# A change to a kernel

A Trainium2 kernel in raw Bass. Each change is traced through the code before it is run; then its result is given, and at the end why.

## The inputs

From the reference program:

~~~python
D_MODEL = 2048
BATCH = 1
SEQ = 256
DEPTH = 1
Q_BLOCK = 128
ROPE_THETA = 10000.0
NORM_EPS = 1e-6
MLA_HEADS = 8
MLA_NOPE_DIM = 128
MLA_ROPE_DIM = 64
MLA_V_DIM = 128
MLA_Q_LORA = 512
MLA_KV_LORA = 256
MLA_OUT = MLA_HEADS * MLA_V_DIM
DIFF_HEADS = 4
DIFF_HEAD_DIM = 128
DIFF_V_DIM = 2 * DIFF_HEAD_DIM
DIFF_W = DIFF_HEADS * 2 * DIFF_HEAD_DIM
DIFF_OUT = DIFF_HEADS * DIFF_V_DIM
MIX_WIDTH = MLA_OUT + DIFF_OUT
IN_SPLITS = (MLA_Q_LORA, MLA_KV_LORA, MLA_ROPE_DIM, DIFF_W, DIFF_W, DIFF_W)
IN_WIDTH = sum(IN_SPLITS)
MEM_TOKENS = 256
X_HEADS = 4
X_HEAD_DIM = 128
X_WIDTH = X_HEADS * X_HEAD_DIM
FFN_HIDDEN = int(math.ceil(8 * D_MODEL / 3 / 256) * 256)
PLE_DIM = 256
HEAD_DIM = 128
ATTN_HEADS = 8
RET_HEADS = 8
ATTN_WIDTH = ATTN_HEADS * HEAD_DIM
RET_WIDTH = RET_HEADS * HEAD_DIM
MIX_WIDTH_2 = ATTN_WIDTH + RET_WIDTH
IN_COLS = 3 * ATTN_WIDTH + 4 * RET_WIDTH
D_FF = -(-(8 * D_MODEL) // (3 * 256)) * 256
MOBA_BLOCK = 256
MOBA_TOPK = 3
MOBA_Q_CHUNK = 32
def setup_inputs(seed=0):
    out = dict(first_inputs(seed))
    for name, value in second_inputs(seed + 1).items():
        if name != "x":
            out[name + "_2"] = value
    return out
def setup_inputs(seed=0):
    import zlib
    import numpy as np
    out = dict(_drawn_inputs(seed))
    spreads = {}
    factors = {'g_q_lat': 8.0,
     'g_kv_lat': 8.0,
     'g_diff_sub': 3.783,
     'g_xattn': 8.0,
     'g_mem': 8.0,
     'g_ffn': 3.384,
     'q_norm_2': 8.0,
     'k_norm_2': 8.0,
     'g_ret_2': 2.997,
     'g_ple_2': 22.25,
     'b_ple_gate_2': 200.0}
    for name, (base, spread) in spreads.items():
        noise = np.random.default_rng([zlib.crc32(name.encode()), seed]).standard_normal(out[name].shape)
        drawn = base * np.exp(spread * noise) if base else spread * noise
        out[name] = __import__('jax').numpy.asarray(drawn.astype(out[name].dtype))
    for name, factor in factors.items():
        out[name] = (out[name] * factor).astype(out[name].dtype)
    return out
~~~

## The kernel

This version passes the check below. Parts that the changes do not touch are left out, as marked.

~~~python
from contextlib import ExitStack, contextmanager
import numpy as np
import concourse.bass as bass
from concourse import mybir
F32 = mybir.dt.float32
F32R = mybir.dt.float32r
I32 = mybir.dt.int32
ALU = mybir.AluOpType
ACT = mybir.ActivationFunctionType
AX = mybir.AxisListType
P = 128
T = 256
TT = T // P
D = 2048
KC = D // P
CB = 4
NB = CB * P
UK = 2
UE = UK * NB
RING = 4
MLA_H, NOPE, ROPE, Q_LAT, KV_LAT = 8, 128, 64, 512, 256
# ... lines 22 to 32 left out
BCOLS = CB * T
NBD = D // NB
# ... lines 35 to 67 left out
    def add(self, n=1):
        self.fixed += n
        return self.value()
# ... lines 71 to 109 left out
def two_blocks(nc: bass.Bass, stream, mem_in, mem_tok, x_in, x_tok, p_in, decay_in, vectors, rows_in,
               head_rows, consts, tables, positions, out):
    with ExitStack() as ctx:
        def sb(name, shape, dt=F32):
            return ctx.enter_context(nc.sbuf_tensor(name, shape, dt))
        def sem(name):
            return ctx.enter_context(nc.semaphore(name))
# ... lines 117 to 120 left out
        norm_hi = sb("norm_hi", [P, KC * T], F32R)
        norm_lo = sb("norm_lo", [P, KC * T], F32R)
        mix_hi = sb("mix_hi", [P, KC * T], F32R)
        mix_lo = sb("mix_lo", [P, KC * T], F32R)
        heads = sb("heads", [P, 14 * BCOLS])
        tmp_a = sb("tmp_a", [P, BCOLS])
        tmp_b = sb("tmp_b", [P, BCOLS])
        tmp_c = sb("tmp_c", [P, BCOLS])
        tmp_d = sb("tmp_d", [P, BCOLS])
# ... lines 130 to 144 left out
        pt = ctx.enter_context(nc.psum_tensor("pt", [P, 2, 2 * T], F32))
# ... lines 146 to 161 left out
        w_hi_ready = sem("w_hi_ready")
        raw_read = sem("raw_read")
        w_used = sem("w_used")
        block_taken = sem("block_taken")
        block_turned = sem("block_turned")
# ... lines 167 to 172 stand in the diff
        squares_ready = sem("squares_ready")
        sums_done = sem("sums_done")
        root_ready = sem("root_ready")
        hi_ready = sem("hi_ready")
        kept_scaled = sem("kept_scaled")
# ... lines 178 to 199 left out
        def chunks(t, first, n=CB):
            return t[:, first * T:(first + n) * T]
        def block_of(t, b):
            return t[:, bass.ds(b * BCOLS, BCOLS)]
        def x_of(b):
            return x[:, :].rearrange("p (t d) -> p t d", t=TT)[:, :, b * NB:(b + 1) * NB]
        def tile_of(t, i):
            return t[:, i * NB:(i + 1) * NB]
        def by_tile(ap):
            return ap.rearrange("p (t n) -> p t n", t=TT)
# ... lines 210 to 227 left out
        def probs_of(n):
            kind, h = JOBS[n]
            if kind == "diff":
                return (tmp_b, tmp_d)[n % 2]
            if kind == "cross":
                return (tmp_a, tmp_b)[h // 2][:, h % 2 * 2 * T:(h % 2 + 1) * 2 * T]
# ... lines 234 to 240 left out
        both_pt = pt[:, :, :].rearrange("p a b -> p (a b)")
# ... lines 242 to 246 left out
        AQ, AK, AV, RQ, RK, RV, RG = 0, 8, 16, 24, 32, 40, 48
        PP = 0
        NU = KC // UK
# ... lines 250 to 252 left out
        TURN_AT = 1
# ... lines 254 to 289 left out
        def _(pool):
# ... lines 291 to 301 left out
            for part in range(2):
                pool.wait_ge(squares_ready, NBD + part * (2 + NBD // 2))
                pool.dma_start(x[:, half:], mem_tok[:, part * half:(part + 1) * half]).then_inc(mem_tok_landed, 16)
# ... lines 305 to 313 left out
            for half in range(2):
                pool.wait_ge(scores_done, N_MOBA + 4 * (half + 1))
                for i, first in enumerate((AQ, AK)):
                    pool.dma_start(chunks(heads, first + half * CB), block_of(decay_in, 2 * i + half))                        .then_inc(decay_landed[half], 16)
# ... lines 318 to 321 left out
        def _(pe):
            units, blocks, operands, evicts, rotated = (Tally() for _ in range(5))
            job = [0]
            norm, mix = (norm_hi, norm_lo), (mix_hi, mix_lo)
            def one_block(n_units, act, k0=0, token_major=False, need=None, mid=None, width=NB, per=UK,
                          by_tile=False, part=None, back=0):
                mids = mid or {}
                act_hi, act_lo = act
                part = part or range(n_units)
# ... lines 331 to 387 left out
            def turns_read():
                if operands.fixed:
                    pe.wait_ge(operand_ready, operands.value())
                if evicts.fixed:
                    pe.wait_ge(heads_ready, evicts.fixed)
            def turn(src, ready=None, n=CB, split=True, kept=False):
# ... lines 394 to 400 left out
                last.then_inc(block_turned, 1)
                operands.add(int(split))
# ... lines 403 to 405 left out
            def turn_hidden():
                turn(of_block(tmp_b))
            def turn_x(b):
                return lambda: turn(lambda c, t: x_of(b)[:, t, c * P:(c + 1) * P])
            def turn_final(b):
                return lambda: turn(of_block(block_of(heads, Y // CB + b)), (final_ready, b + 1))
            def turn_rotated():
                turn(of_block(tmp_a), (rope_ready, rotated.add()), split=False, kept=True)
# ... lines 414 to 418 left out
            def turn_ret(half):
                def src(c, t):
                    at = (RQ + 4 * half + c) * T + t * P
                    return heads[:, at:at + P]
                turn(src, (kept_scaled, 2 + half + 1))
            def turn_keys():
                turn(of_block(chunks(heads, XK)), (keys_scaled, 1), split=False, kept=True)
            def operand_need(base):
                return lambda ki: (operand_ready, base + ki * UK // CB + 1)
            def residual(n_units, act, need=None, first=None, turned=turn_x, first_need=None):
                for b in range(NBD):
                    mid = {TURN_AT: turned(b - 1)} if b else first
                    one_block(n_units, act, token_major=True, need=need if b else first_need or need, mid=mid)
            def output(need, mids):
                early, late = range(NU // 2), range(NU // 2, NU)
# ... lines 434 to 443 stand in the diff
                              mid={TURN_AT: turn_x(NBD - 1)} if g == 0 else None)
                    one_block(NU, norm, token_major=True)
                    base = operands.fixed
                    with turns(pe, n - 1, {units: 2 * NU, blocks: 2, operands: 1}):
                        one_block(NU, norm, token_major=True)
                        one_block(NU, norm, token_major=True)
                        operands.add()
                    down = operand_need(base)
                    nd = n * CB // UK
                    for b in range(NBD):
                        one_block(nd, mix, token_major=True, need=down,
                                  mid={TURN_AT: turn_hidden} if b == 0 and n < CB else None)
                    if n == CB:
                        operands.add()
                    if g == len(GROUPS) - 1:
                        operands.add(NBD - 1)
            def scores(n):
# ... lines 461 to 471 left out
                if kind == "ret":
                    for kk in range(TT):
                        last = pe.matmul(dst[:, kk * (T + P):(kk + 1) * T],
                                         heads[:, (RK + h) * T + kk * P:(RK + h) * T + (kk + 1) * P],
                                         heads[:, (RQ + h) * T + kk * P:(RQ + h + 1) * T],
# ... lines 477 to 548 left out
            one_block(NU, mix, token_major=True, need=lambda ki: (operand_ready, ki + 1 if ki < 2 else ki // 2 + 2))
            one_block(NU, mix, token_major=True)
            one_block(NU, norm, token_major=True, need=operand_need(NBD + 1))
            operands.add(2 * NBD + 1)
            one_block(U_KV, norm, token_major=True, width=KV_W, per=KV_K,
                      mid={2: lambda: turn(of_block(tmp_a), (block_taken, 3))})
            lat = Q_LAT // P // UK
            one_block(lat, mix, need=lambda ki: (operand_ready, 2 * NBD + 2))
            one_block(lat, mix, mid={0: lambda: turn(of_block(tmp_b), (block_taken, 4), n=3, kept=True)})
            for i in range(4):
                one_block(1, mix, k0=CB, token_major=i >= 2, need=lambda ki: (operand_ready, 2 * NBD + 3))
            one_block(lat, mix, token_major=True)
            def whole(mid, act=norm):
                one_block(NU, act, token_major=True, mid=mid)
            whole({1: turn_rotated, 3: lambda: (scores(0), scores(1)), 7: lambda: (transposes(0), transposes(1))})
            for n in range(2, MLA_H, 2):
                whole({3: lambda: (scores(n), scores(n + 1), values(n - 2), values(n - 1)),
# ... lines 566 to 568 left out
            whole({2: lambda: (scores(n), values(n - 2), values(n - 1)), 5: lambda: scores(n + 1)})
            whole({1: lambda: (scores(n + 2), transposes(n), transposes(n + 1)),
                   4: lambda: (scores(n + 3), values(n), values(n + 1))})
            pe.wait_ge(head_split, MLA_H)
            base = operands.fixed
# ... lines 574 to 576 left out
            one_block(NU, norm, need=operand_need(base + 2), mid={TURN_AT: turn_x(NBD - 1)})
            attend(N_CROSS, X_H)
            need = operand_need(operands.fixed)
            residual(CB // UK, mix, need=lambda ki: (head_split, MLA_H + UK * (ki + 1)))
            mlp(need)
            need = operand_need(operands.fixed - (NBD - 1))
            assert blocks.fixed + 1 == B_AQ
            one_block(NU, norm, token_major=True, need=need, mid={TURN_AT: turn_final(NBD - 1)})
            for b in range(4):
                whole({})
            whole({})
            n = N_MOBA
            whole({3: lambda: (scores(n), scores(n + 1)), 7: lambda: (transposes(n), transposes(n + 1))})
            for n in range(N_MOBA + 2, N_RET, 2):
                whole({3: lambda: (scores(n), scores(n + 1), values(n - 2), values(n - 1)),
                       7: lambda: (transposes(n), transposes(n + 1))})
            n = N_RET
            whole({2: lambda: (values(n - 2), values(n - 1))})
            for n in range(N_RET, len(JOBS), 4):
# ... lines 596 to 602 stand in the diff
            mlp(operand_need(base + 2))
            base = operands.fixed - (NBD - 1)
            last = blocks.fixed
            operands.add()
            for b in range(NBD):
                one_block(1, mix, token_major=True, need=lambda ki: (operand_ready, base + NBD),
                          mid={0: lambda: turn(lambda c, t: x_of(NBD - 1)[:, t, c * P:(c + 1) * P],
                                               (block_taken, last))} if b == 1 else None)
            for b in range(NBD):
                one_block(NU, norm, token_major=True, need=lambda ki: (operand_ready, base + NBD + (ki * UK >= 12)),
                          by_tile=b == NBD - 1)
            assert units.fixed == UNITS
        @block.scalar
        def _(act):
            raws, units, taken, rows, turned, hidden, squared_turns, finals, norms = (Tally() for _ in range(9))
            job = [0]
            def take_raw():
# ... lines 620 to 622 left out
                if raws.turn is not None:
# ... lines 624 to 626 left out
            def split(n):
                for _ in range(n):
                    if units.turn is None and units.fixed == UNITS:
# ... lines 630 to 634 left out
                    act.activation(w_hi[:, (units.fixed - 1) % RING, :], src, ACT.Copy).then_inc(w_hi_ready, 1)
            def during(n, at=None):
                for i in range(n):
                    split(1)
                    if at and i in at:
                        at[i]()
            def wait_taken(n=1):
                act.wait_ge(block_taken, taken.add(n))
            def wait_rows():
                act.wait_ge(rows_ready, rows.add())
            def hi_gained(src, dst, b, name, n=CB):
                for c in range(n):
                    last = act.activation(dst[:, bass.ds(b * BCOLS + c * T, T)], src[:, c * T:(c + 1) * T], ACT.Copy,
                                          scale=gain(name, b * CB + c))
                last.then_inc(hi_ready, 1)
            def token_squares(src, which, b, out):
                for t in range(TT):
                    at = t * NBD + b
                    last = act.activation(tile_of(out, t), src[:, t, :], ACT.Square, accum_out=ssq[:, which, at:at + 1])
                last.then_inc(squares_ready, 1)
            def turned_hi(b, name):
                act.wait_ge(block_turned, turned.add())
                hi_gained(both_pt, norm_hi, b, name)
            def x_hi_turned(b, name):
                act.wait_ge(x_turned, squared_turns.add())
                hi_gained(tmp_c[:, :], norm_hi, b, name)
# ... lines 661 to 670 stand in the diff
                act.wait_ge(w_used, units.value(RING - 1))
                src = acc[:, taken.fixed % 2, :]
                taken.add()
                for t in range(TT):
                    for i in range(parts):
                        at = t * NB + i * width
                        last = act.activation(junk[:, at:at + width], src[:, at:at + width], ACT.Square,
                                              scale=scale[:, t:t + 1] if scale is not None else 1.0,
                                              accum_out=dst[:, t * parts + i:t * parts + i + 1])
                last.then_inc(squares_ready, 1)
            def column_root(r):
                act.wait_ge(mean_ready, norms.add())
                act.activation(r, r, ACT.Sqrt).then_inc(root_ready, 1)
            def output(name, at):
# ... lines 685 to 693 stand in the diff
                src = acc[:, taken.fixed % 2, :]
                taken.add()
                for t in range(TT):
                    last = act.activation(tile_of(tmp_d, t), tile_of(src, t), ACT.Sigmoid, scale=r_col[:, t:t + 1])
                last.then_inc(func_ready, 1)
            def mlp(name, next_name, final=False, beside=None):
                def hidden_hi(i):
                    act.wait_ge(hidden_turned, hidden.add())
                    act.activation(block_of(mix_hi, i), tmp_c[:, :], ACT.Copy).then_inc(hi_ready, 1)
                def last_hidden_hi(i):
                    act.wait_ge(block_turned, turned.add())
                    act.activation(block_of(mix_hi, i), both_pt, ACT.Copy).then_inc(hi_ready, 1)
# ... lines 706 to 709 left out
                for g, n in enumerate(GROUPS):
                    nd = n * CB // UK
                    if g == 0:
                        split(2)
                        turned_hi(NBD - 1, name)
# ... lines 715 to 720 left out
                    gate()
                    up()
                    with turns(act, n - 1, {units: 2 * NU, raws: 2 * NU, taken: 2, hidden: 1}) as i:
# ... lines 724 to 726 left out
                        gate()
                        up()
                    last = g == len(GROUPS) - 1
                    for b in range(NBD):
# ... lines 731 to 739 left out
                        if b and last:
                            x_hi_turned(b - 1, next_name)
                        split(nd - 5)
                        if last:
                            wait_taken()
                            token_squares(x_of(b), 0, b, tmp_a)
                        else:
                            taken.add()
                        if last and final:
                            act.wait_ge(final_ready, finals.add())
                            token_squares(by_tile(block_of(heads, Y // CB + b)), 1, b, tmp_d)
# ... lines 751 to 780 left out
            def keep(n):
# ... lines 782 to 794 left out
                else:
                    act.activation(chunks(mix_hi, h, 1), po[:, n % 2, 0:T], ACT.Copy).then_inc(hi_ready, 1)
# ... lines 797 to 833 left out
            act.activation(tmp_c[:, SINES], tmp_c[:, SINES], ACT.Sin).then_inc(func_ready, 1)
# ... lines 835 to 851 left out
            act.wait_ge(block_turned, turned.add())
# ... lines 853 to 858 left out
            act.wait_ge(block_turned, turned.add())
# ... lines 860 to 863 left out
            for half in range(2):
                rows_ = slice(half * P // 2, (half + 1) * P // 2)
# ... lines 866 to 878 left out
            during(NU, {0: lambda: mem_squares(0), 1: lambda: evicted(QR), 2: lambda: mem_squares(1),
                        3: lambda: exps_of(0), 7: lambda: copies_of(0)})
            during(NU, {2: lambda: mem_squares(2), 3: lambda: exps_of(2), 4: lambda: keep_of(0),
                        5: lambda: mem_squares(3), 7: lambda: copies_of(2)})
            during(NU, {2: lambda: column_root(r_mem), 3: lambda: exps_of(4),
                        4: lambda: keep_of(2), 7: lambda: copies_of(4)})
            during(NU, {3: lambda: exps_of(6), 4: lambda: keep_of(4), 5: lambda: evicted(XK),
                        7: lambda: copies_of(6)})
            n = MLA_H
            during(NU, {2: lambda: exps(n), 3: lambda: keep_of(n - 2),
                        5: lambda: exps(n + 1)})
            during(NU, {1: lambda: (copies_of(n), exps(n + 2)), 4: lambda: (exps(n + 3), keep_of(n)),
                        7: lambda: column_root(r_head[:, 0, 0:4])})
            output("g_xattn", {0: lambda: copies_of(n + 2), 2: lambda: keep_of(n + 2),
                               3: lambda: kept_hi(8, "g_diff_sub", (0, 1, 0, 1)),
                               5: lambda: column_root(r_head[:, 1, 0:4]),
                               7: lambda: kept_hi(12, "g_diff_sub", (0, 1, 0, 1))})
            split(2)
            turned_hi(NBD - 1, "g_xattn")
# ... lines 898 to 902 left out
            act.activation(chunks(heads, XQ + 2, 2), acc[:, taken.fixed % 2, 2 * T:], ACT.Copy)\
# ... lines 904 to 907 left out
            for b in range(NBD):
                split(CB // UK)
                if b:
                    turned_hi(b - 1, "g_ffn")
                wait_taken()
                token_squares(x_of(b), 0, b, tmp_c)
            mlp("g_ffn", "g_mix_2", True)
            def head_squares():
                block_squares(head_sq[:, 0, :], tmp_b, 4, P)
            def head_root():
                column_root(r_head[:, 0, :])
            during(NU, {1: lambda: (turned_hi(NBD - 1, "g_mix_2"), column_root(r_final)), 2: lambda: column_root(r_col),
                        6: head_squares, 7: head_root})
            for b in range(3):
                during(NU, {6: head_squares, 7: head_root})
            during(NU)
            during(NU)
            n = N_MOBA
            during(NU, {3: lambda: exps_of(n), 7: lambda: copies_of(n)})
            for b in range(3):
                n = N_MOBA + 2 * (b + 1)
                during(NU, {3: lambda: exps_of(n), 4: lambda: keep_of(n - 2),
                            7: lambda: copies_of(n)})
            n = N_RET
            during(NU, {2: lambda: keep_of(n - 2)})
            during(NU, {3: lambda: keep_of(n), 5: lambda: keep_of(n + 2), 7: lambda: column_root(r_head[:, 0, :])})
# ... lines 934 to 940 stand in the diff
                act.activation(mix_hi[:, 0:2 * T], tab[:, 0:2 * T], ACT.Copy).then_inc(hi_ready, 1)
            mlp("g_ffn_2", "g_ple_2", beside=embedding_hi)
            split(2)
            turned_hi(NBD - 1, "g_ple_2")
            split(1)
# ... lines 946 to 948 left out
            for b in range(NBD - 1):
                split(NU)
                wait_taken()
                act.activation(tmp_b[:, :], tmp_a[:, :], ACT.Sigmoid).then_inc(func_ready, 1)
            split(NU)
            for t in range(TT):
# ... lines 955 to 958 left out
                act.activation(tile_of(tmp_b, t), tile_of(tmp_a, t), ACT.Sigmoid).then_inc(func_ready, 1)
            assert units.fixed == UNITS and raws.fixed == UNITS
        @block.vector
        def _(dve):
            raws, units, ends, taken, his, squared, sums, roots_n, funcs, rows, own, evicted, roped, moved = (
# ... lines 964 to 970 left out
            def split(n):
                for _ in range(n):
                    if units.turn is None and units.fixed == UNITS:
# ... lines 974 to 979 left out
            def during(n, at=None):
                for i in range(n):
                    split(1)
                    if at and i in at:
                        at[i]()
# ... lines 985 to 1024 left out
            def turned_low(b, name):
                low_gained(both_pt, (norm_hi, norm_lo), b, name)
            def column_norm(name, n_units):
# ... lines 1028 to 1030 left out
                turned_low(NBD - 1, name)
# ... lines 1032 to 1047 left out
            def low_gained(src, dst, b, name, n=CB, first=0, done=operand_ready):
                dve.wait_ge(hi_ready, his.add())
                dst_hi, dst_lo = dst
                for c in range(n):
                    at = bass.ds(b * BCOLS + (first + c) * T, T)
                    last = dve.scalar_tensor_tensor(out=dst_lo[:, at], in0=src[:, c * T:(c + 1) * T],
                                                    scalar=gain(name, b * CB + c), in1=dst_hi[:, at].bitcast(F32),
                                                    op0=ALU.mult, op1=ALU.subtract)
                last.then_inc(done, 1)
            def rotated_from(src, cos, sin, d, took_by=None):
                by = dict(t=TT, d=d)
                half = d // 2
                src, prod, turned = (t.rearrange("p (t h d) -> p t h d", **by) for t in (src, tmp_a[:, :], tmp_b[:, :]))
# ... lines 1061 to 1066 left out
                dve.tensor_tensor(turned[:, :, :, 0:half], src[:, :, :, half:d], sin[:, :, :, 0:half], ALU.mult)
                (took_by or link)(dve.tensor_tensor(turned[:, :, :, half:d], src[:, :, :, 0:half], sin[:, :, :, half:d],
                                                    ALU.mult))
                dve.tensor_tensor(tmp_a[:, :], tmp_a[:, :], tmp_b[:, :], ALU.add).then_inc(rope_ready, 1)
                roped.add()
            def rotate(n_units, cos, sin, d=P):
                rotated_from(block_end(n_units), cos, sin, d, took)
            def turn_quarters(dst, rows, quarters):
# ... lines 1075 to 1102 stand in the diff
                dve.wait_ge(func_ready, funcs.add())
# ... lines 1104 to 1110 stand in the diff
                    split(1)
                    split(NU - 1)
                    take_times(NU, tmp_b, tmp_a)
                    split(1)
                for g, n in enumerate(GROUPS):
                    nd = n * CB // UK
                    if g == 0:
                        column_norm(name, NU)
                        dve.sem_inc(rows_ready, 1)
                        rows.add()
                    else:
                        split(NU - 1)
                    gate()
# ... lines 1124 to 1126 left out
                    with turns(dve, n - 1, {units: 2 * NU, raws: 2 * NU, ends: 2 * NU, taken: 2, funcs: 1,
# ... lines 1128 to 1133 left out
                        hidden_low(i, tmp_c[:, :])
                        split(NU - 6)
                        gate()
                        up()
                    last = g == len(GROUPS) - 1
                    for b in range(NBD):
                        if b and last:
                            if final:
                                dve.wait_ge(final_ready, b)
# ... lines 1143 to 1149 stand in the diff
                            split(1)
                            low_gained(tmp_c[:, :], (norm_hi, norm_lo), b - 1, next_name)
                        elif b == 0 and n == CB:
                            split(1)
                            turn_hidden(range(2))
# ... lines 1155 to 1157 left out
                            hidden_low(n - 1, tmp_c[:, :])
                        else:
                            split(2)
                            if b == 0:
                                hidden_low(n - 1, both_pt)
# ... lines 1163 to 1167 left out
                        if last and final:
                            if b == 0:
                                dve.wait_ge(final_landed, 16)
                            dve.tensor_tensor(by_tile(block_of(heads, Y // CB + b)), x_of(b), row_of(G_ROW, b),
# ... lines 1172 to 1174 left out
            def maxima(n):
# ... lines 1176 to 1178 left out
                if kind == "ret":
# ... lines 1180 to 1183 left out
                    dst = tmp_c[:, n % 2 * 2 * T:(n % 2 + 1) * 2 * T]
# ... lines 1185 to 1206 left out
            def normalise(n):
# ... lines 1208 to 1215 left out
                if kind == "diff":
                    link(dve.tensor_scalar(sum_[:, TT:w], sum_[:, TT:w], lam[:, 0:1], None, ALU.mult))
                    for t in range(TT):
                        p2 = chunks(prob, TT + t, 1)
                        last = dve.tensor_scalar(p2, p2, sum_[:, TT + t:TT + t + 1], None, ALU.mult)
                    link(last)
                    for t in range(TT):
                        last = dve.scalar_tensor_tensor(out=chunks(prob, t, 1), in0=chunks(prob, t, 1),
                                                        scalar=sum_[:, t:t + 1], in1=chunks(prob, TT + t, 1),
# ... lines 1225 to 1230 left out
            def split_head(n):
                kind, h = JOBS[n]
                if kind in SPLIT:
                    low(chunks(mix_lo, h, 1), po[:, n % 2, 0:T], chunks(mix_hi, h, 1), head_split)
# ... lines 1235 to 1242 left out
            def diff_scale(half):
                column_inverse(r_head[:, half, 0:4])
                link(dve.tensor_scalar(r_head[:, half, 0:4], r_head[:, half, 0:4], 1.0 - LAMBDA_INIT, None, ALU.mult))
                o = chunks(heads, DQ + 4 * half).rearrange("p (i d) -> p i d", d=2 * P)
                r = r_head[:, half, 0:4].rearrange("p (i o) -> p i o", o=1).broadcast_to([P, 4, 2 * P])
                dve.tensor_tensor(o, o, r, ALU.mult).then_inc(kept_scaled, 1)
            def ret_norm(half):
                by_row = chunks(heads, RQ + 4 * half).rearrange("p (i d) -> p i d", d=P)
                column_inverse(r_head[:, half, :])
                r = r_head[:, half, :].rearrange("p (i o) -> p i o", o=1).broadcast_to([P, 4 * TT, P])
                link(dve.tensor_tensor(by_row, by_row, r, ALU.mult))
            def ret_gate(half):
# ... lines 1255 to 1264 stand in the diff
            dve.memset(ones[:, :], 1.0).then_inc(ones_ready, 1)
            dve.memset(chunks(heads, KR, 1)[P // 2:P, :], 0.0)
            dve.memset(chunks(heads, KR + 1, 1)[0:P // 2, :], 0.0)
            dve.wait_ge(vec_landed, 16)
            dve.tensor_tensor(lam[:, 0:2], vec[:, VCOL["lambda_q1"]:VCOL["lambda_q1"] + 2],
                              vec[:, VCOL["lambda_k1"]:VCOL["lambda_k1"] + 2], ALU.mult).then_inc(lam_ready, 1)
            def mem_low(i):
                dve.wait_ge(hi_ready, his.add())
                for c in range(*MEM_PARTS[i]):
                    last = dve.scalar_tensor_tensor(out=chunks(mix_lo, c, 1), in0=chunks(heads, MEM_IN + c, 1),
                                                    scalar=gain("g_mem", c), in1=chunks(mix_hi, c, 1).bitcast(F32),
                                                    op0=ALU.mult, op1=ALU.subtract)
                last.then_inc(operand_ready, 1)
            def x_low(b):
                low_gained(block_of(heads, X_IN // CB + b), (norm_hi, norm_lo), b, "g_mix")
# ... lines 1280 to 1284 left out
            dve.wait_ge(rows_ready, rows.add())
            dve.wait_ge(con_landed, 2 * 16)
            n = TT * N_FREQ
            angle, turn_n, cosines, sines = (tmp_c[:, i * n:(i + 1) * n] for i in range(4))
# ... lines 1289 to 1295 left out
            for part in TWO_PI_PARTS:
                link(dve.scalar_tensor_tensor(out=angle, in0=turn_n, scalar=-part, in1=angle, op0=ALU.mult,
# ... lines 1298 to 1301 left out
            rows.add()
# ... lines 1303 to 1307 left out
            take_plain(NU, chunks(heads, XK))
# ... lines 1309 to 1313 left out
            take_plain(NU, chunks(heads, XV))
# ... lines 1315 to 1320 left out
            rows.add()
# ... lines 1322 to 1347 left out
            key, spare, turned = (chunks(tmp_d, i, 1)[:, 0:TT * ROPE] for i in range(3))
# ... lines 1349 to 1391 left out
            def scale_memory(first):
                for t in range(TT):
                    rows_ = tile_of(chunks(heads, first), t)
# ... lines 1395 to 1446 left out
            def gained_tables():
                dve.wait_ge(tab_landed, 16)
                dve.wait_ge(gains_landed, 16)
                for i, (cos, sin) in enumerate(((cos_q, sin_q), (cos_k, sin_k))):
# ... lines 1451 to 1453 left out
                    for half in range(2):
                        to, by = slice(half * P // 2, (half + 1) * P // 2), slice((1 - half) * P // 2, (2 - half) * P // 2)
                        last = dve.tensor_tensor(by_tok[2][:, :, to], by_tok[3][:, :, to], g[:, :, by], ALU.mult)
# ... lines 1457 to 1481 left out
            def rotate_normed(cos, sin):
# ... lines 1483 to 1486 left out
                took(dve.tensor_tensor(tmp_c[:, :].rearrange("p (i d) -> p i d", d=P),
                                       src.rearrange("p (i d) -> p i d", d=P), r, ALU.mult))
                rotated_from(tmp_c[:, :], cos, sin, P)
            def final_rows(t):
                for i in range(NBD):
                    dve.tensor_scalar(x_of(i)[:, t, :], tile_of(block_of(heads, Y // CB + i), t), r_final[:, t:t + 1],
# ... lines 1493 to 1495 left out
            during(NU, {1: lambda: column_mean(r_final, 0), 2: lambda: (turned_low(NBD - 1, "g_mix_2"), final_inverse()),
# ... lines 1497 to 1499 left out
            for first, tables_ in ((AQ, (cos_q, sin_q)), (AQ + CB, (cos_k, sin_k)), (AK, (cos_k, sin_k))):
                during(NU, {**by_quarter(first), 6: token_head_mean, 7: lambda: rotate_normed(*tables_)})
            during(NU, {**by_quarter(AK + CB), 6: lambda: take_token_major(NU, AV, 8 * P, 0, r_col),
                        7: lambda: final_rows(0)})
            during(NU, {6: lambda: take_token_major(NU, AV, 8 * P, 1, r_col), 7: lambda: final_rows(1)})
            n = N_MOBA
            during(NU, {3: lambda: maxima_of(n), 5: lambda: normalise_of(n), 6: rotate_ret,
                        7: lambda: first_turn(RQ)})
            for n in range(N_MOBA + 2, N_RET, 2):
                first = RQ + (n - N_MOBA) // 2 * CB
                during(NU, {0: lambda: second_turn(first - CB), 1: lambda: maxima_of(n), 4: lambda: normalise_of(n),
                            5: lambda: split_heads(n - 2), 6: rotate_ret, 7: lambda: first_turn(first)})
            n = N_RET
            during(NU, {0: lambda: second_turn(RK + CB), 3: lambda: split_heads(n - 2), 6: lambda: take_token_major(NU, RV, 8 * P, 0, r_col)})
            during(NU, {1: lambda: maxima_of(n), 3: lambda: maxima_of(n + 2),
                        6: lambda: (take_token_major(NU, RV, 8 * P, 1, r_col),
# ... lines 1516 to 1522 stand in the diff
                low(mix_lo[:, 0:2 * T], tab[:, 0:2 * T], mix_hi[:, 0:2 * T])
            mlp("g_ffn_2", "g_ple_2", beside=embedding_low)
            column_mean(r_col, 0)
            for b in range(NBD):
                take_plain(1, block_of(heads, PP // CB + b))
                split(1)
                if b == 1:
                    turned_low(NBD - 1, "g_ple_2")
# ... lines 1531 to 1533 left out
            def biased(src, b, t):
                return dve.scalar_tensor_tensor(out=tile_of(tmp_a, t), in0=tile_of(src, t), scalar=r_col[:, t:t + 1],
                                                in1=tile_of(heads[:, B_ROW * T:B_ROW * T + D], b), op0=ALU.mult,
                                                op1=ALU.add)
            for b in range(NBD - 1):
# ... lines 1539 to 1544 left out
                link(dve.tensor_tensor(tmp_b[:, :], tmp_b[:, :], block_of(heads, b), ALU.mult))
                dve.tensor_tensor(x_of(b), x_of(b), by_tile(tmp_b[:, :]), ALU.add).then_inc(out_ready, 1)
# ... lines 1547 to 1551 left out
            for t in range(TT):
                dve.wait_ge(func_ready, funcs.add())
                gated, added = tile_of(tmp_b, t), tile_of(block_of(heads, b), t)
                link(dve.tensor_tensor(gated, gated, added, ALU.mult))
                dve.tensor_tensor(x_of(b)[:, t, :], x_of(b)[:, t, :], gated, ALU.add).then_inc(out_ready, 1)
            assert units.fixed == UNITS and raws.fixed == UNITS
def weight_units(w, columns=None):
    if columns is not None:
# ... lines 1560 to 1575 left out
def mlp_units(gate, up, down):
    parts, b0 = [], 0
    for n in GROUPS:
        g = weight_units(gate[:, b0 * NB:(b0 + n) * NB]).reshape(n, -1, P, UE)
        u = weight_units(up[:, b0 * NB:(b0 + n) * NB]).reshape(n, -1, P, UE)
        parts += [part for pair in zip(g, u) for part in pair]
# ... lines 1582 to 1653 left out
~~~

## The check

Each version is built for the chip and then run in the instruction-level simulator with its race detector on. The run must end, and the outputs must be finite and agree with the reference within bounds. A version can fail by a data race, a semaphore race, a deadlock, NaN or inf, wrong values, a read of memory that it has not written, or a refusal by the build. The simulator fills memory that was never written with NaN and refuses most reads of bytes that still belong to an earlier tile. The race detector takes semaphore waits and drains, with what follows from them, as order. Queue order serves between TensorE's matmuls and transposes, except in the row-tile case below; on another engine it does not order a compute instruction's write after an earlier compute instruction's read, whatever the distance. It also counts as data races, when nothing orders them, two engines on one PSUM bank and 32-partition quadrant, reads included; two matmuls from different row tiles of one tiling mode into one bank and quadrant; and two Pool instructions in which different Q7 cores both read or both write the same 16 partitions, the cores being counted from each operand's start partition. A wait on an engine's compute instruction covers its earlier compute instructions. Most reads of SBUF or PSUM bytes last written under another tensor's name are refused, padding included.

## Change 1, to the kernel above

~~~diff
--- before.py
+++ after.py
@@ -167,6 +167,7 @@
         hidden_turned = sem("hidden_turned")
         x_turned = sem("x_turned")
         rows_turned = sem("rows_turned")
+        kept_turned = sem("kept_turned")
         final_ready = sem("final_ready")
         mean_ready = sem("mean_ready")
         rows_ready = sem("rows_ready")
@@ -434,10 +435,10 @@
                 one_block(NU, mix, token_major=True, mid=mids, part=early)
                 one_block(NU, mix, token_major=True, mid={ki - 4: mids[ki] for ki in mids if ki >= 4}, part=early)
                 one_block(NU, mix, token_major=True, need=need, part=late, back=1)
-                one_block(NU, mix, token_major=True, part=late, mid={5: turn_x(0)})
+                one_block(NU, mix, token_major=True, part=late)
                 for b in range(2, NBD):
                     one_block(NU, mix, token_major=True)
-                operands.add(2)
+                operands.add(3)
             def mlp(need):
                 for g, n in enumerate(GROUPS):
                     one_block(NU, norm, token_major=True, need=need if g == 0 else None,
@@ -596,7 +597,8 @@
                 whole({1: lambda: (scores(n), scores(n + 1)),
                        3: lambda: (values(n), values(n + 1), scores(n + 2), scores(n + 3)),
                        5: lambda: (values(n + 2), values(n + 3))})
-            whole({5: lambda: turn_ret(0)})
+            whole({})
+            operands.add()
             pe.wait_ge(head_split, nth(len(JOBS), SPLIT))
             base = operands.fixed - 1
             output(lambda ki: (operand_ready, base + ki * UK // CB - 1), {3: lambda: turn_ret(1)})
@@ -661,10 +663,14 @@
             def evicted(first):
                 act.wait_ge(block_turned, turned.add())
                 act.activation(chunks(heads, first), both_pt, ACT.Copy).then_inc(heads_ready, 1)
-            def kept_hi(first, name, gains):
-                act.wait_ge(block_turned, turned.add())
+            def kept_hi(first, name, gains, src=None):
+                if src is None:
+                    src = both_pt
+                    act.wait_ge(block_turned, turned.add())
+                else:
+                    act.wait_ge(kept_turned, 1)
                 for c, g in enumerate(gains):
-                    last = act.activation(chunks(mix_hi, first + c, 1), chunks(both_pt, c, 1), ACT.Copy,
+                    last = act.activation(chunks(mix_hi, first + c, 1), chunks(src, c, 1), ACT.Copy,
                                           scale=gain(name, g))
                 last.then_inc(hi_ready, 1)
             def block_squares(dst, junk, parts, width, scale=None):
@@ -685,9 +691,10 @@
                 def squares(b):
                     wait_taken()
                     token_squares(x_of(b), 0, b, tmp_a)
-                during(2 * NU, {**at, 11: lambda: squares(0), 13: lambda: turned_hi(0, name), 15: lambda: squares(1)})
+                during(2 * NU, {**at, 11: lambda: squares(0), 15: lambda: squares(1)})
                 for b in range(2, NBD):
-                    during(NU, {4: lambda: x_hi_turned(b - 1, name)})
+                    during(NU, {0: lambda: x_hi_turned(0, name) if b == 2 else None,
+                                5: lambda: x_hi_turned(b - 1, name)})
                     squares(b)
             def gate():
                 act.wait_ge(w_used, units.value(RING - 1))
@@ -934,7 +941,7 @@
             taken.add(8)
             during(NU, {3: lambda: keep_of(n + 4), 5: lambda: keep_of(n + 6), 6: gate,
                         7: lambda: column_root(r_head[:, 1, :])})
-            during(NU, {5: lambda: kept_hi(8, "g_ret_2", range(4)), 6: gate})
+            during(NU, {5: lambda: kept_hi(8, "g_ret_2", range(4), tmp_c), 6: gate})
             output("g_ffn_2", {3: lambda: kept_hi(12, "g_ret_2", range(4, 8))})
             def embedding_hi():
                 act.wait_ge(p_landed, 16)
@@ -1075,28 +1082,39 @@
                 for to in quarters:
                     for of in range(P // 32):
                         to_rows = dst[to * 32:(to + 1) * 32, :].rearrange("p (c t n) -> p t c n", t=TT, c=CB)
-                        src = rows[of * 32:(of + 1) * 32, :, :].rearrange("p t (c n) -> p t c n", c=CB)
                         last = dve.transpose(to_rows[:, :, :, of * 32:(of + 1) * 32],
-                                             src[:, :, :, to * 32:(to + 1) * 32])
+                                             rows[of * 32:(of + 1) * 32, :, :, to * 32:(to + 1) * 32])
                 return last
+            def by_row(ap):
+                return ap.rearrange("p t (c n) -> p t c n", c=CB)
+            def turn_kept(quarter):
+                rows_ = chunks(heads, RQ).rearrange("p (c t n) -> p t c n", c=CB, t=TT)
+                last = turn_quarters(tmp_c[:, :], rows_, (quarter,))
+                if quarter == 3:
+                    last.then_inc(kept_turned, 1)
             def turn_rows(first, quarters):
                 if quarters[0] == 0:
                     dve.wait_ge(rope_ready, roped.fixed)
-                last = turn_quarters(chunks(heads, first), by_tile(tmp_a[:, :]), quarters)
+                last = turn_quarters(chunks(heads, first), by_row(by_tile(tmp_a[:, :])), quarters)
                 if quarters[-1] == 3:
                     last.then_inc(rows_turned, 1)
                     moved.add()
             def turn_x(b, quarter):
-                last = turn_quarters(tmp_c[:, :], x_of(b), (quarter,))
+                last = turn_quarters(tmp_c[:, :], by_row(x_of(b)), (quarter,))
                 if quarter == 3:
                     last.then_inc(x_turned, 1)
             def output(name, at):
                 def take(b, n_units=NU):
                     take_added(n_units, b)
                     squared.add()
-                during(2 * NU, {**at, 10: lambda: take(0, 12), 14: lambda: (turned_low(0, name), take(1, 4))})
+                during(2 * NU, {**at, 10: lambda: take(0, 12),
+                                **{11 + i: lambda i=i: turn_x(0, i) for i in range(3)},
+                                14: lambda: (turn_x(0, 3), take(1, 4))})
+                def first_low():
+                    low_gained(tmp_c[:, :], (norm_hi, norm_lo), 0, name)
                 for b in range(2, NBD):
-                    during(NU, {**{i: lambda i=i: turn_x(b - 1, i) for i in range(4)},
+                    during(NU, {0: first_low if b == 2 else lambda: None,
+                                **{1 + i: lambda i=i: turn_x(b - 1, i) for i in range(4)},
                                 5: lambda: low_gained(tmp_c[:, :], (norm_hi, norm_lo), b - 1, name),
                                 6: lambda: take(b)})
             def gate(dst=tmp_a):
@@ -1104,7 +1122,7 @@
                 take_times(NU, dst, tmp_d)
             def mlp(name, next_name, final=False, aside=None, beside=None):
                 def turn_hidden(quarters):
-                    return turn_quarters(tmp_c[:, :], by_tile(tmp_b[:, :]), quarters)
+                    return turn_quarters(tmp_c[:, :], by_row(by_tile(tmp_b[:, :])), quarters)
                 def hidden_low(i, src):
                     low(block_of(mix_lo, i), src, block_of(mix_hi, i))
                 def up():
@@ -1143,7 +1161,7 @@
                             rows_ = by_tile(block_of(heads, Y // CB + b - 1)) if final else x_of(b - 1)
                             for quarter in range(4):
                                 split(1)
-                                turned = turn_quarters(tmp_c[:, :], rows_, (quarter,))
+                                turned = turn_quarters(tmp_c[:, :], by_row(rows_), (quarter,))
                             turned.then_inc(x_turned, 1)
                             if beside and b == NBD - 1:
                                 beside()
@@ -1255,10 +1273,10 @@
                 by_head = chunks(heads, RQ + 4 * half).rearrange("p (h t d) -> p h t d", h=4, d=P)
                 gate_ = chunks(heads, RG + 4 * half).rearrange("p (t h d) -> p h t d", h=4, d=P)
                 dve.tensor_tensor(by_head, by_head, gate_, ALU.mult).then_inc(kept_scaled, 1)
-            def kept_low(first, name, gains):
+            def kept_low(first, name, gains, rows_=both_pt):
                 dve.wait_ge(hi_ready, his.add())
                 for c, g in enumerate(gains):
-                    last = dve.scalar_tensor_tensor(out=chunks(mix_lo, first + c, 1), in0=chunks(both_pt, c, 1),
+                    last = dve.scalar_tensor_tensor(out=chunks(mix_lo, first + c, 1), in0=chunks(rows_, c, 1),
                                                     scalar=gain(name, g), in1=chunks(mix_hi, first + c, 1).bitcast(F32),
                                                     op0=ALU.mult, op1=ALU.subtract)
                 last.then_inc(operand_ready, 1)
@@ -1516,7 +1534,9 @@
                                     head_mean(P, EPS, DIFF_H + R_H // 2, 0))})
             during(NU, {0: lambda: ret_norm(0), 1: lambda: maxima_of(n + 4), 3: lambda: maxima_of(n + 6),
                         6: lambda: (head_mean(P, EPS, DIFF_H + R_H, 1), gate(chunks(heads, RG)))})
-            during(NU, {0: lambda: (ret_gate(0), ret_norm(1)), 6: lambda: kept_low(8, "g_ret_2", range(4)),
+            during(NU, {0: lambda: (ret_gate(0), ret_norm(1)),
+                        **{1 + i: lambda i=i: turn_kept(i) for i in range(4)},
+                        6: lambda: kept_low(8, "g_ret_2", range(4), tmp_c),
                         7: lambda: (gate(chunks(heads, RG + CB)), ret_gate(1))})
             output("g_ffn_2", {4: lambda: kept_low(12, "g_ret_2", range(4, 8))})
             def embedding_low():
~~~

### Trace

1. The hunks, in order:
- A new semaphore `kept_turned` is made.
- PE `output` loses `turn_x(0)`, and its tally becomes `operands.add(3)`.
- PE drops `turn_ret(0)` and adds one operand instead.
- ACT `kept_hi` gets an optional `src` and waits on `kept_turned`.
- ACT `output` drops `turned_hi(0)` at trip 13. It adds `x_hi_turned(0)` at trip 0 of b=2 and moves the later calls from trip 4 to trip 5.
- The ACT call for retention half 0 reads `tmp_c`.
- DVE `turn_quarters` takes a 4-D source. `by_row` and `turn_kept` are new.
- DVE `output` turns block 0 into `tmp_c` at trips 11 to 14, calls `first_low` at trip 0 of b=2, and moves the turns of block b-1 to trips 1 to 4.
- The two mlp turns wrap their sources in `by_row`.
- `kept_low` gets `rows_`, and the DVE schedule calls `turn_kept` at trips 1 to 4.

2. PE operand count in `output`. Before, `turn_x(0)` ran through `turn`, which does `operands.add(int(split))`, that is 1, followed by `add(2)`. That makes 3 in total. Now `add(3)` gives the same total. DVE supplies `first_low` plus `low_gained` for blocks 1 and 2, each ending in `then_inc(operand_ready, 1)`, so 3 increments. The counts agree.

3. PE count at the retention turn. `turn_ret(0)` added one; `operands.add()` now adds one. `base = operands.fixed - 1` therefore keeps its value. `kept_low(8, ...)` still increments `operand_ready` once. `turn_ret(1)` waits `kept_scaled` at 2+1+1 = 4. The increments are two from `diff_scale` and two from `ret_gate`, which is again 4. This closes.

4. Block-turn counts. PE now issues one `block_turned` increment fewer per `output`, and one fewer for `turn_ret(0)`. On ACT, `turned_hi(0)` is removed and `kept_hi` with `src` skips `turned.add()`. The `x_turned` side gains one DVE increment at `turn_x(0, 3)` and one ACT wait in `x_hi_turned(0, name)`. Both remain matched in sequence: block 0, then 1, then 2.

5. Layout of `turn_kept`. Is the head order kept? `ret_gate` writes `by_head` as (h t d) over `chunks(heads, RQ)`, and the source view splits `(c t n)` with c=4, t=2, n=128. The loop writes `to_rows[:, t, c, of*32..]` from rows `of*32` and columns `to*32`. PE formerly read `(RQ + c) * T + t * P` for the same chunk. The map is the same transpose. For the other callers, `by_row` performs the split that used to be inside the loop, so their blocks do not change. The views have a partition dimension and three free dimensions, 32×2×4×32, as before.

6. Retention data order. At trip 0 DVE runs `ret_gate(0)` and then `ret_norm(1)`. `ret_norm` ends in `link(dve.tensor_tensor(...))`. `link` is used elsewhere between a DVE write and its immediate reader, so it waits on the instruction; a wait covers earlier DVE instructions. `turn_kept(0)` at trip 1 therefore reads settled `RQ` data. The instructions of `ret_norm(1)` touch `RQ + 4`, not `RQ..RQ+3`. This closes.

7. Retention consumer order. `turn_kept(3)` increments `kept_turned` to 1, and it is the last of the four quarters. ACT waits on 1 at trip 5, converts, and raises `hi_ready`. DVE `kept_low` at trip 6 waits for `hi_ready`. All `tmp_c` values are ready. The semaphore is raised once and waited for once, so no semaphore race appears. `kept_hi` for the diff heads still takes the PSUM branch.

8. Next write of `tmp_c` after `kept_low(8)`. It is `turn_x(0, 0)` at trip 11 of the second `output`. In between stand `ret_gate(1)`, the gate take and `take(0, 12)` at trip 10. The `took` helper is used in `rotate_normed` directly ahead of a read of the same `tmp_c`, so it acts as a DVE self-wait as well. `take_added` is left out, but the old schedule too needed it to order `x` before the turn. ACT's reads are covered by the `hi_ready` wait in `kept_low`. No fault is shown here.

9. First half of `output` on DVE. Trip 10 takes block 0, trips 11, 12 and 13 turn quarters 0, 1 and 2, and trip 14 turns quarter 3 and takes block 1. The four quarters write distinct 32-partition groups of `tmp_c`. `x_of(0)` and `x_of(1)` are disjoint columns, so the take beside the turn does not alter its source.

10. b=2 by hand:
- Trip 0: ACT does `x_hi_turned(0)`, reading `tmp_c`. DVE does `first_low`, which waits `hi_ready` and then reads all four chunks of `tmp_c` with `scalar_tensor_tensor`; the last one does `last.then_inc(operand_ready, 1)`.
- Trip 1: DVE does `split(1)` and then `turn_x(1, 0)`, whose `dve.transpose` writes `tmp_c[0:32, :]`.

Is that overwrite ordered after DVE's own reads? The check states that queue order on DVE does not order a write after an earlier read, whatever the distance. Some wait on DVE must cover `first_low`.

11. Candidates for that wait. `low_gained` ends in a bare increment of `operand_ready` with no `link`. `turn_x` and `turn_quarters` contain no wait. Only `split(1)` stands between. Its body is partly left out. Its printed partner is ACT's copy into `w_hi` with `w_hi_ready`, where the ring has RING = 4 slots. A wait for the new unit's high half leads back through `w_used` to a matmul some four units earlier. That matmul can depend on DVE's split of that earlier unit, but not on `first_low`, which follows the previous unit's split.

12. Could another path lead through `operand_ready`? PE for b=2 runs `one_block(NU, mix, token_major=True)` with no `need` and no `mid`, so it does not wait for the new norm operand there. ACT's next action at trips 1 to 4 is weight splitting, and its wait in `x_hi_turned(1)` at trip 5 comes after the writes. Nothing returns to DVE before `turn_x(1, 0)`.

13. Comparison with the former schedule. It had `low_gained` at trip 5, then `take(b)` at trip 6, then the first turn at trip 0 of the next block. A take with its self-wait separated the read from the write. For b=3 the new code still has that: reads at trip 5, take at 6, `turn_x(2, 0)` at 1. Only b=2 has the reads and the overwrite one split apart. The fault recurs in both calls of `output`, "g_xattn" first.

14. Correction to the scope: ACT's reads of the same `tmp_c` at trip 0 are safe, since `first_low` waits for the `hi_ready` raised after them. The exposed pair is solely DVE read against DVE write. The values would probably still come out right, because the engine starts in order, but the race detector does not accept that.

15. Deadlock: ACT waits for `x_turned` at trip 0 of b=2, and DVE raised it at trip 14 before needing units of that block. ACT at trip 5 waits for quarter 3 from DVE trip 4, whose splits need only units ACT has already made. No cycle appears.

16. Weighing: counts, layout and cross-engine handoffs hold. The pair `first_low` reading `tmp_c` and `turn_x(1, 0)` writing it has no printed wait between. The hidden lines of DVE `split` are the only place where one could stand, and nothing in its job calls for a self-wait. The forecast is a data race on `tmp_c`, first met in the cross-attention `output`.

Verdict before the run: it fails with a data race (chance of passing: 17 in 100).

### Result

The version failed with a data race.

~~~text
RaceCondition: Single-core race (core 0)
WRITE(tmp_c) without proper synchronization with prior op READ(tmp_c) which is DVE instruction #417, but this WRITE is only synchronized with DVE instructions through #414.
Prior Instruction I-15178 : DVE TensorScalarPtr wait:S[hi_ready]>=22 out=[dt.float32r@norm_lo_set:[[4096, 128], [1, 256]]] in=[dt.float32@tmp_c_set:[[1024, 128], [1, 256]], dt.float32@vec_set+22:[[132, 128], [1, 1]], dt.float32@norm_hi_set:[[4096, 128], [1, 256]]] op0=AluOpType.mult reverse0=False op1=AluOpType.subtract reverse1=False apply_transpose=False is_tensor_scalar_addr=False is_scalar_tensor_tensor=True is_tensor_tensor_scan=False negate_second_output=False 
Current Instruction I-15184 : DVE StreamTranspose out=[dt.float32@tmp_c_set:[[1024, 32], [128, 2], [256, 4], [1, 32]]] in=[dt.float32@x_set+512:[[4096, 32], [2048, 2], [128, 4], [1, 32]]] 
~~~

## Trying a fix

Steps 10 to 13 found this fault. `first_low` reads `tmp_c` in DVE #417 behind `hi_ready` >= 22; the transpose from `x_set+512` is `turn_x(1, 0)`, covered only through #414. Moving `first_low` ahead of `take(1, 4)` supplies order.

~~~diff
--- before.py
+++ after.py
@@ -692,8 +692,8 @@
                     wait_taken()
                     token_squares(x_of(b), 0, b, tmp_a)
-                during(2 * NU, {**at, 11: lambda: squares(0), 15: lambda: squares(1)})
+                during(2 * NU, {**at, 11: lambda: squares(0), 14: lambda: x_hi_turned(0, name),
+                                15: lambda: squares(1)})
                 for b in range(2, NBD):
-                    during(NU, {0: lambda: x_hi_turned(0, name) if b == 2 else None,
-                                5: lambda: x_hi_turned(b - 1, name)})
+                    during(NU, {5: lambda: x_hi_turned(b - 1, name)})
                     squares(b)
             def gate():
@@ -1108,12 +1108,12 @@
                     take_added(n_units, b)
                     squared.add()
-                during(2 * NU, {**at, 10: lambda: take(0, 12),
-                                **{11 + i: lambda i=i: turn_x(0, i) for i in range(3)},
-                                14: lambda: (turn_x(0, 3), take(1, 4))})
                 def first_low():
                     low_gained(tmp_c[:, :], (norm_hi, norm_lo), 0, name)
+                during(2 * NU, {**at, 10: lambda: take(0, 12),
+                                **{11 + i: lambda i=i: turn_x(0, i) for i in range(2)},
+                                13: lambda: (turn_x(0, 2), turn_x(0, 3)),
+                                14: lambda: (first_low(), take(1, 4))})
                 for b in range(2, NBD):
-                    during(NU, {0: first_low if b == 2 else lambda: None,
-                                **{1 + i: lambda i=i: turn_x(b - 1, i) for i in range(4)},
+                    during(NU, {**{1 + i: lambda i=i: turn_x(b - 1, i) for i in range(4)},
                                 5: lambda: low_gained(tmp_c[:, :], (norm_hi, norm_lo), b - 1, name),
                                 6: lambda: take(b)})
~~~

ACT's `squares(1)` waits for the take that now follows `first_low`, and its later weight halves are what DVE's splits wait for, likely by trip 1, so `turn_x(1, 0)` is ordered. Counts and the order of `hi_ready` increments stay. All four quarters end at trip 13, before ACT's wait at 14, which should avoid a cycle. The left-out split and take, and the untested retention half, are the remaining risks. Chance of passing: 79 in 100.

The patched version passed the check.

The run confirms that the patched version passes, with the order now real rather than the check quieted; it was not run on a chip. That `split` waits for ScalarE's later weight halves is a guess at left-out lines. The pass shows that some wait now covers the reads of `first_low`, but not whether it stands in a split or in the take that follows them. The patch gives up the delay of block 0's conversions to b=2 and puts quarters 2 and 3 in one trip, a hunk that no run tested alone. The VectorE turn into `tmp_c` stays.

## Why change 1 failed

The deciding rule comes from the check: on VectorE, queue order does not order a write after an earlier read, whatever the distance. Before the change, block 0's low half was computed from `both_pt` in PSUM, so those reads could not meet a later write of `tmp_c`.

Probably only the checker objects. The Trainium skill's TensorE page calls VectorE's queue a strict FIFO. The stale data that the skill's VectorE page measures between two VectorE instructions came from a read after a write, and one intervening instruction removed it. The pair here is a write after a read. That it would come out right is inferred, since the failing version was not run on a chip.

The trace in hindsight. The forecast of a data race on `tmp_c` was right. Step 10 decided it by placing `first_low`'s reads at trip 0 against the write at trip 1; steps 11 and 12 then looked for a wait and found none in the printed lines. Step 8 rested on the left-out bodies of `took` and `take_added`, and step 11 on the partly left-out body of `split`; the message settles the latter doubt for this pair. Step 13's view that b=3 is safe fits the patched version, which leaves that schedule in place, though the self-wait it ascribes to the take stands in no printed line. The pair reported is the b=2 one, and the pass shows no second fault behind it.

To carry over. When a step's reads are moved onto a shared scratch tensor, check that the same engine's next write of that tensor comes after an explicit drain or a wait that covers those reads, directly or through another engine. This holds for compute instructions on every engine but TensorE. An increment raised for another engine gives no such order until the writing engine waits for it or for something that follows from it.
